# A change to a kernel

A Trainium2 kernel in Tile. Each change is traced through the code before it is run; then its result is given, and at the end why.

## The inputs

From the reference program:

~~~python
D_MODEL = 1024
BATCH = 1
SEQ = 256
DEPTH = 2
HEAD_DIM = 64
D_MIX = D_MODEL
N_HEADS_A = 4
N_HEADS_B = 4
N_HEADS_C = D_MIX // HEAD_DIM - N_HEADS_A - N_HEADS_B
ROPE_DIM = HEAD_DIM // 4
ROPE_THETA = 500000.0
MOBA_BLOCK = 256
MOBA_TOPK = 3
DSA_TOPK = 256
IDX_HEADS = 8
IDX_DIM = 64
Q_BLOCK = 128
D_FF = 2816
N_MOD = 9
RMS_EPS = 1e-6
NEG = -1e30
SPLIT_SIZES = (N_HEADS_A * HEAD_DIM, N_HEADS_A * HEAD_DIM, N_HEADS_A * HEAD_DIM,
               N_HEADS_B * HEAD_DIM, N_HEADS_B * HEAD_DIM, N_HEADS_B * HEAD_DIM,
               IDX_HEADS * IDX_DIM, IDX_DIM, IDX_HEADS,
               N_HEADS_C * HEAD_DIM, N_HEADS_C * HEAD_DIM, N_HEADS_C * HEAD_DIM)
D_IN = sum(SPLIT_SIZES)
DEPTH_2 = 4
N_MIXERS = 3
N_A = (DEPTH_2 + 2) // 3
N_B = (DEPTH_2 + 1) // 3
N_C = DEPTH_2 // 3
EPS = 1e-6
CONV_W = 4
N_MEM = 256
M_D_INNER = 2 * D_MODEL
M_HEAD_DIM = 64
M_HEADS = M_D_INNER // M_HEAD_DIM
M_GROUPS = 8
M_STATE = 128
M_IN = M_D_INNER + M_CONV_DIM + M_HEADS
def setup_inputs(seed=0):
    out = dict(first_inputs(seed))
    for name, value in second_inputs(seed + 1).items():
        if name != "x":
            out[name + "_2"] = value
    return out
def setup_inputs(seed=0):
    import zlib
    import numpy as np
    out = dict(_drawn_inputs(seed))
    spreads = {}
    factors = {'qk_g': 8.0,
     'out_g': 3.321,
     'ln_xattn_2': 8.0,
     'ln_mem_2': 8.0,
     'ln_ffn_2': 2.743,
     'm_conv_b_2': 6.522,
     'm_d_2': 4.96,
     'm_norm_w_2': 3.453,
     'h_lower_bounds_2': 8.0,
     'h_norm_w_2': 7.475,
     'g_a_log_2': 2.693,
     'g_norm_w_2': 8.0,
     'f_conv_b_2': 8.0}
    for name, (base, spread) in spreads.items():
        noise = np.random.default_rng([zlib.crc32(name.encode()), seed]).standard_normal(out[name].shape)
        drawn = base * np.exp(spread * noise) if base else spread * noise
        out[name] = __import__('jax').numpy.asarray(drawn.astype(out[name].dtype))
    for name, factor in factors.items():
        out[name] = (out[name] * factor).astype(out[name].dtype)
    return out
~~~

## The kernel

This version passes the check below. Parts that the changes do not touch are left out, as marked.

~~~python
from contextlib import ExitStack, contextmanager
import numpy as np
import concourse.bass as bass
import concourse.tile as tile
from concourse import mybir
F32 = mybir.dt.float32
F32R = mybir.dt.float32r
BF16 = mybir.dt.bfloat16
AF = mybir.ActivationFunctionType
OP = mybir.AluOpType
AX = mybir.AxisListType
PSUM = bass.MemoryType.PSUM
P = 128
T = 256
D = 1024
KC = D // P
# ... lines 17 to 34 left out
def _consts():
    i = np.arange(P)
    r, c = i[:, None], i[None, :]
    same = (r // 64) == (c // 64)
# ... lines 39 to 48 left out
    f = np.concatenate([np.asarray(m[k], np.float32) for k in CONSTS], axis=1)
    pos = np.arange(T, dtype=np.float32)
    inv = np.float32(500000.0) ** (-np.arange(0, 16, 2, dtype=np.float32) / np.float32(16))
    ang = pos[:, None] * inv[None, :].astype(np.float32)
    cos, sin = np.cos(ang).astype(np.float32), np.sin(ang).astype(np.float32)
    rope = np.concatenate([cos, cos, -sin, sin], axis=1).reshape(2, P, 32)
    rope = np.ascontiguousarray(rope.transpose(1, 0, 2)).reshape(P, 64)
    return np.ascontiguousarray(np.concatenate([f, rope], axis=1))
def _prepare(i):
    i = {k: np.ascontiguousarray(np.asarray(v)) for k, v in i.items()}
    def cols(a):
        return a.reshape(-1, P).T
    def pad(a):
        out = np.zeros((a.shape[0], P), a.dtype)
        out[:, : a.shape[1]] = a
        return out.T
    def pad32(a):
        out = np.zeros((a.shape[0], P), a.dtype)
        out[:, 32 : 32 + a.shape[1]] = a
        return out.T
    def up(w, order=None):
        lead, n = w.shape[:-2], w.shape[-1]
        w = w.reshape(-1, KC, P, n // P, P)
        if order is not None:
            w = w[:, :, :, order]
        nb = w.shape[3]
        w = w.reshape(-1, KC, P, nb // 2, 2 * P).transpose(0, 3, 2, 1, 4)
        return np.ascontiguousarray(w).reshape(*lead, nb // 2, P, KC * 2 * P)
    def down(w):
        lead, k = w.shape[:-2], w.shape[-2]
        w = w.reshape(-1, k // 256, 2, P, D).transpose(0, 1, 3, 2, 4)
        return np.ascontiguousarray(w).reshape(*lead, k // 256, P, 2 * D)
    def wide(w):
        lead, n = w.shape[:-2], w.shape[-1]
        w = w.reshape(-1, 2, 4, P, n).transpose(0, 1, 3, 2, 4)
        return np.ascontiguousarray(w).reshape(*lead, 2, P, 4 * n)
    def flat(w):
        lead, n = w.shape[:-2], w.shape[-1]
        w = w.reshape(-1, KC, P, n).transpose(0, 2, 1, 3)
        return np.ascontiguousarray(w).reshape(*lead, P, KC * n)
    o = {}
    o["xT"] = np.ascontiguousarray(i["x"][0].T.reshape(KC, P, T).transpose(1, 0, 2)).reshape(P, KC * T)
    o["memT"] = np.ascontiguousarray(i["mem_2"][0].T.reshape(KC, P, T).transpose(1, 0, 2)).reshape(P, KC * T)
    vec = {
# ... lines 93 to 96 left out
        "m_d": cols(np.repeat(i["m_d_2"], 64, axis=1)), "m_norm_w": cols(i["m_norm_w_2"]),
# ... lines 98 to 101 left out
    o["cols"] = np.ascontiguousarray(np.concatenate([vec[k] for k, _ in COLS], axis=1))
    assert o["cols"].shape == (P, NCOL)
    o["consts"] = _consts()
    o["qkg"] = np.ascontiguousarray(np.broadcast_to(i["qk_g"].reshape(1, -1), (P, DEPTH * 4 * 64)))
    w = i["w_ada"].reshape(DEPTH, D, 36, 2, P)
    o["ada"] = np.ascontiguousarray(w.transpose(0, 2, 4, 3, 1)).reshape(DEPTH, 36, P, 2 * D)
    o["crow"] = np.ascontiguousarray(np.broadcast_to(i["c"].reshape(1, D), (P, D)))
    o["w1"], o["w3"], o["w2"] = up(i["ffn_w1"]), up(i["ffn_w3"]), down(i["ffn_w2"])
    w = i["w_in"]
    seg = lambda a, b: w[..., a:b]
    o["wix1"] = wide(np.concatenate([seg(1536, 1792), seg(2112, 2120)], axis=-1))
    o["wix2"] = wide(np.concatenate([seg(1792, 2048), seg(2048, 2112)], axis=-1))
    o["wtok"] = up(np.concatenate([seg(0, 1536), seg(3144, 3656)], axis=-1))
    o["wqkc"] = up(seg(2120, 3144), [0, 4, 1, 5, 2, 6, 3, 7])
    o["wout"] = down(i["w_out"])
    o["xq"], o["xo"] = up(i["xa_q_2"]), down(i["xa_o_2"])
    w = i["xa_kv_2"]
    o["xk"] = up(w[..., :D])
    o["xv"] = up(w[..., D:])
    pad128 = lambda w: np.concatenate([w, np.zeros((*w.shape[:-1], P - w.shape[-1]), w.dtype)], axis=-1)
    w = i["m_in_w_2"]
    order = [b for g in range(8) for b in (16 + 2 * g, 17 + 2 * g, 32 + g, 40 + g, 2 * g, 2 * g + 1)]
    o["min"] = up(w[..., : 48 * P], order)
# ... lines 125 to 133 stand in the diff
    o["gin"] = up(w[..., : 48 * P], order)
    z16 = np.zeros((*w.shape[:-1], 16), w.dtype)
    o["gab"] = flat(pad128(np.concatenate([w[..., 6144:6160], z16, w[..., 6160:6176]], axis=-1)))
    o["gout"] = down(i["g_out_w_2"])
    w = i["f_up_2"]
    o["fg"], o["fu"], o["fd"] = up(w[..., :FF]), up(w[..., FF:]), down(i["f_down_2"])
    return o
def _shape_like(prepared):
    return {k: v.shape for k, v in prepared.items()}
class Normed:
    def __init__(self, net, e, sums, cols=False, out=None):
        self.net, self.e, self.sums, self.cols, self.out, self.r, self.then = net, e, sums, cols, out, None, None
    def finish(self):
        self.r = self.net.rstd(self.sums, self.cols, self.out)
        if self.then is not None:
            self.then()
class Net:
    def __init__(self, tc, a, out):
# ... lines 152 to 159 left out
        self.ps = pool("ps", 2, space=PSUM)
        self.dp = pool("dram", 1, space=bass.MemoryType.DRAM)
        self.side = []
        self.pieces, self.share, self.first, self.r0 = 2, 0, False, None
# ... lines 164 to 169 left out
        before = self.tp
# ... lines 171 to 177 left out
    def t(self, shape, tag, dtype=F32, bufs=None, pool=None):
        pool = pool or self.tp
        k = {} if bufs is None else {"bufs": bufs}
        return pool.tile(list(shape), dtype, tag=tag, name=self.name(tag), **k)
    def bank(self, tag, bufs):
        return self.ps.tile([P, 512], F32, tag=tag, name=self.name(tag), bufs=bufs)
    def acc_bank(self):
        return self.bank("acc", 4)
    def up_bank(self):
        return self.bank("up", 2)
    def ms_bank(self):
# ... lines 189 to 192 left out
    def split(self, src, hi, lo, engine=None):
        a = self.nc.scalar.activation(hi, src, AF.Copy)
        return a, (engine or self.nc.vector).tensor_tensor(lo, src, hi.bitcast(F32), op=OP.subtract)
    def slab(self, src, n=2048):
        w = self.t([P, 2048], "w", pool=self.wp)[:, :n]
        if not self.first:
            self.nc.sync.dma_start(w, src)
        hi = self.t([P, 2048], "wh", F32R, pool=self.sp)[:, :n]
        lo = self.t([P, 2048], "wl", F32R, pool=self.sp)[:, :n]
        m = n // self.pieces
        for k in range(0, n, m):
            if self.first:
                self.nc.sync.dma_start(w[:, k : k + m], src[:, k : k + m])
            e = self.nc.gpsimd if n - k <= self.share * m else self.nc.vector
            s = self.split(w[:, k : k + m], hi[:, k : k + m], lo[:, k : k + m], e)
# ... lines 208 to 211 left out
        return hi, lo
    def up_slab(self, src):
        h, l = self.slab(src)
        return h.rearrange("p (k n) -> p k n", k=KC), l.rearrange("p (k n) -> p k n", k=KC)
    def down_slab(self, src):
        h, l = self.slab(src)
        return h.rearrange("p (k n) -> p k n", k=2), l.rearrange("p (k n) -> p k n", k=2)
    def mm(self, out, lhsT, rhs, start, stop):
        self.link(self.nc.tensor.matmul(out, lhsT=lhsT, rhs=rhs, start=start, stop=stop, skip_group_check=True))
# ... lines 221 to 225 left out
    def chained(self):
        before, self.chain = self.chain, True
        yield
        self.chain = before
    def mm3(self, out, a, b, start, stop):
        self.mm(out, a[0], b[0], start, False)
        self.mm(out, a[0], b[1], False, False)
        self.mm(out, a[1], b[0], False, stop)
    def transpose(self, out, src, n=P):
        self.link(self.nc.tensor.transpose(out, src, self.ident[:n, :n]))
    def rsqrt(self, out, src, scale):
        self.act(out, src, AF.Ln, bias=self.eps, scale=scale)
        self.act(out, out, AF.Exp, scale=-0.5)
# ... lines 239 to 241 left out
        nc.vector.tensor_scalar(v, src, scale, EPS, op0=OP.mult, op1=OP.add)
# ... lines 243 to 261 left out
    def silu(self, out, src, bias=0.0):
        self.act(out, src, AF.Silu, bias=bias)
# ... lines 264 to 286 left out
        self.one = c.tile([P, 1], F32, name="one")
# ... lines 288 to 328 left out
        self.pieces = 2
# ... lines 330 to 347 left out
        for _ in range(n):
# ... lines 349 to 403 left out
    def parts_of(self, x, gain, eh, el, sums=True):
        nc, q = self.nc, None
        for n in range(KC):
            g = gain[:, n : n + 1]
            hi = eh[:, n, :T]
# ... lines 409 to 446 left out
    def scale(self, out, ps, r):
        n = out.shape[1]
        self.nc.vector.tensor_tensor(
            out, ps.rearrange("p (b t) -> p b t", b=n), r[:, :T].unsqueeze(1).to_broadcast([P, n, T]), op=OP.mult
        )
    def project(self, src, n, tag, bufs=2, bank=None):
        w = self.up_slab(src)
        ps = (bank or self.up_bank)()
        self.up_pair([ps[:, :T], ps[:, T:]], w, n)
        y = self.t([P, 2, T], tag, bufs=bufs)
        self.scale(y, ps, n.r)
        return y
    def accs(self):
        b = [self.acc_bank() for _ in range(4)]
        return [b[n // 2][:, (n % 2) * T : (n % 2 + 1) * T] for n in range(8)]
    def down_step(self, acc, w, j, g, first, last, banks=range(4)):
        for n in [2 * b + k for b in banks for k in range(2)]:
            c = slice(n * P, (n + 1) * P)
            self.mm3(acc[n], (w[0][:, j, c], w[1][:, j, c]), g, first and n % 2 == 0, last)
    def down_pair(self, acc, w, g, first, last):
        for banks in [range(b, b + 1) for b in range(4)] if last else [range(4)]:
            for j in range(2):
                self.down_step(acc, w, j, g(j), first and j == 0, last and j == 1, banks)
    def up_block(self, out, w, j, h, first, last=True):
        c = slice(j * P, (j + 1) * P)
        for k in range(KC):
            self.mm3(out, (w[0][:, k, c], w[1][:, k, c]), (h[0][:, k], h[1][:, k]), first and k == 0, last and k == KC - 1)
    def up_pair(self, out, w, n):
        if n.r is not None:
            for j in range(2):
                self.up_block(out[j], w, j, n.e, j == 0 or out[0].shape[-1] > T)
            return
        for high in (True, False):
            for k in range(KC):
                for j in range(2):
                    c = slice(j * P, (j + 1) * P)
                    if high:
                        self.mm(out[j], w[0][:, k, c], n.e[0][:, k], k == 0 and (j == 0 or out[0].shape[-1] > T), False)
                        self.mm(out[j], w[1][:, k, c], n.e[0][:, k], False, False)
                    else:
                        self.mm(out[j], w[0][:, k, c], n.e[1][:, k], False, k == KC - 1)
                if not high and k == 3:
                    with self.chained():
                        n.finish()
    def split_act(self, g, tag="g"):
        hi = self.t([P, T], tag + "h", F32R)
        lo = self.t([P, T], tag + "l", F32R)
        self.split(g, hi, lo)
        return hi, lo
    def residual(self, acc, gate=None):
        for n in range(8):
            if gate is None:
                self.nc.vector.tensor_tensor(self.x[:, n], acc[n], self.x[:, n], op=OP.add)
            else:
                self.nc.vector.scalar_tensor_tensor(
                    self.x[:, n], acc[n], gate[:, n : n + 1], self.x[:, n], op0=OP.mult, op1=OP.add
                )
    def glu(self, part, down, side):
        ns = FF // 256
        prev = acc = None
        def step(s, g):
            w = self.down_slab(down[s])
            self.down_pair(acc, w, lambda j: [x[:, j * T : (j + 1) * T] for x in g], s == 0, s == ns - 1)
        for s in range(ns):
            g = self.t([P, 2, T], "g")
            part(s, g)
            gs = [self.t([P, 512], "g" + x, F32R) for x in "hl"]
            self.split(g.rearrange("p b t -> p (b t)"), *gs)
            if s == 0:
                acc = self.accs()
            else:
                step(s - 1, prev)
            prev = gs
            side(s)
        step(ns - 1, prev)
        return acc
    def swiglu(self, l, i):
# ... lines 524 to 526 left out
        def part(s, g):
            s1 = self.t([P, 2, T], "s1")
            if s == 0:
                ps = [self.acc_bank() for _ in range(4)]
                for k, x in enumerate((w1, w3)):
                    w = self.up_slab(x[0])
                    self.up_pair([b[:, : T + 2] for b in ps[2 * k : 2 * k + 2]], w, e)
# ... lines 534 to 536 left out
                for j in range(4):
                    self.scale(y[:, j : j + 1], ps[j][:, :T], e.r)
                    nc.vector.tensor_copy(c[:, j : j + 1], ps[j][:, T : T + 1])
                for j in range(2):
                    self.silu(s1[:, j], y[:, j], c[:, j : j + 1])
                    nc.vector.scalar_tensor_tensor(
                        g[:, j], y[:, 2 + j], c[:, 2 + j : 3 + j], s1[:, j], op0=OP.add, op1=OP.mult
                    )
                return
            ps = []
            for x in (w1, w3):
                w = self.up_slab(x[s])
                ps.append(self.up_bank())
                self.up_block(ps[-1][:, :T], w, 0, h, True)
                self.up_block(ps[-1][:, T:], w, 1, h, False)
            ps = [x.rearrange("p (b t) -> p b t", b=2) for x in ps]
            self.silu(s1, ps[0])
            nc.vector.tensor_tensor(g, ps[1], s1, op=OP.mult)
        acc = self.glu(part, a["w2"][l, i], lambda s: self.run_side(1 + s % 2))
        self.residual(acc, self.mod_gate(l, 2 * i, 0.5))
    def proj_tokens(self, name, l, n, h):
        return self.proj_tokens_from(self.a[name][l], n, h)
# ... lines 559 to 567 stand in the diff
            c = slice(t * P, (t + 1) * P)
            for k in range(4):
                kk = 4 * q + k
                self.mm3(ps[t], (h[0][:, kk, c], h[1][:, kk, c]), (wh[:, k], wl[:, k]), kk == 0, kk == KC - 1)
    def rotate(self, q, t=None):
        nc = self.nc
        if t is not None:
            q = q.unsqueeze(1)
        z, n = q.shape[1:3]
        ro = self.rope if t is None else self.rope[:, t : t + 1]
        bc = lambda a, b: ro[:, :, a:b].unsqueeze(2).to_broadcast([P, z, n, b - a])
        u = self.t([P, 8, 16], "ropeu")[:, : z * n].rearrange("p (z n) d -> p z n d", z=z)
        v = self.t([P, 8, 16], "ropev")[:, : z * n].rearrange("p (z n) d -> p z n d", z=z)
        nc.vector.tensor_tensor(u, q[:, :, :, 0:16], bc(0, 16), op=OP.mult)
        nc.vector.tensor_tensor(v[:, :, :, 0:8], q[:, :, :, 8:16], bc(16, 24), op=OP.mult)
        nc.vector.tensor_tensor(v[:, :, :, 8:16], q[:, :, :, 0:8], bc(24, 32), op=OP.mult)
        nc.vector.tensor_tensor(q[:, :, :, 0:16], u, v, op=OP.add)
    def tok_slab(self, l, n, h, out):
        ps = self.up_bank()
        self.proj_pair(ps, self.up_slab(self.a["wtok"][l, n]), h)
        self.nc.scalar.activation(out, ps.rearrange("p (t n) -> p t n", t=2), AF.Copy)
    def qk_heads(self, l, n, k, h, dst):
# ... lines 590 to 595 left out
        nc.vector.tensor_reduce(ss, sq.rearrange("p t (h d) -> p (t h) d", d=64), axis=AX.X, op=OP.add)
# ... lines 597 to 603 left out
        tr = self.acc_bank()
        for b in range(2):
            for t in range(2):
                c = (2 * b + t) * P
                self.transpose(tr[:, c : c + P], q[:, t, b * P : (b + 1) * P])
        nc.scalar.activation(dst, tr.rearrange("p (b t) -> p b t", b=2), AF.Copy)
    def indexer(self, l, h):
# ... lines 611 to 614 left out
        for part in range(2):
            ps = self.proj_tokens(("wix1", "wix2")[part], l, (264, 320)[part], h)
            for t in range(2):
                n = 4 + 2 * part
                q = self.t([P, 6, 64], "qi")
                nc.scalar.activation(
                    q[:, 0 : 4 + part], ps[t][:, 0 : 64 * (4 + part)].rearrange("p (h d) -> p h d", d=64), AF.Copy
                )
                if part == 0:
                    nc.scalar.activation(wi[:, t], ps[t][:, 256:264], AF.Copy)
                else:
                    nc.scalar.activation(q[:, 5], ps[t][:, 256:320], AF.Copy)
                self.rotate(q[:, :n], t)
                tr = self.ms_bank()
                qf = q.rearrange("p h d -> p (h d)")
                for b in range(2 + part):
                    self.transpose(tr[:, b * P : (b + 1) * P], qf[:, b * P : (b + 1) * P])
                nc.scalar.activation(
                    qiT[:, 2 * part : 2 * part + 2, t * P : (t + 1) * P],
                    tr[:, 0 : 2 * P].rearrange("p (b t) -> p b t", b=2), AF.Copy,
                )
                if part:
                    nc.scalar.activation(kiT[:, t * P : (t + 1) * P], tr[:, 2 * P : 3 * P], AF.Copy)
        sc = self.t([P, 384], "isc", bufs=1)
        for j in range(8):
            o = 64 * (j % 2)
            lg = self.acc_bank()
# ... lines 642 to 645 left out
            for t, s in enumerate((slice(0, 128), slice(128, 384))):
                if j == 0:
                    nc.vector.tensor_scalar(sc[:, s], r[:, s], wi[:, t, j : j + 1], None, op0=OP.mult)
                else:
                    nc.vector.scalar_tensor_tensor(
                        sc[:, s], r[:, s], wi[:, t, j : j + 1], sc[:, s], op0=OP.mult, op1=OP.add
                    )
        bias = self.t([P, 384], "selb", BF16, bufs=1)
        for t, s in enumerate((slice(0, 128), slice(128, 384))):
# ... lines 655 to 659 left out
            for _ in range(8):
# ... lines 661 to 668 left out
    def softmax_head(self, qk, j, v, out, bias=None):
# ... lines 670 to 696 left out
        tr = s
# ... lines 698 to 713 left out
        self.act(e, e, AF.Exp, scale=-1.0)
# ... lines 715 to 726 left out
        ps = bank[:, :T]
# ... lines 728 to 736 left out
    def attention(self, l):
# ... lines 738 to 740 left out
        for p in range(2):
            w = self.up_slab(a["wqkc"][l, p])
            q = self.t([P, 2, T], "qkc")
            c = self.t([P, 2], "qkcs")
            ps = [self.acc_bank() for _ in range(2)]
            self.up_pair([b[:, : T + 2] for b in ps], w, e)
            for j in range(2):
                self.scale(q[:, j : j + 1], ps[j][:, :T], e.r)
                nc.vector.tensor_copy(c[:, j : j + 1], ps[j][:, T : T + 1])
                nc.gpsimd.tensor_scalar(q[:, j], q[:, j], c[:, j : j + 1], (0.125, 1.0)[j], op0=OP.add, op1=OP.mult)
            qkc.append(q)
# ... lines 752 to 754 left out
    def attention_heads(self, l, h, qkc):
# ... lines 756 to 760 left out
        for z in range(2):
# ... lines 762 to 770 left out
            for p in range(2):
                o = self.ms_bank()
                for j in range(2):
                    hd = 2 * p + j
                    self.softmax_head(
                        qk, hd, v[:, :, hd * 64 : hd * 64 + 64], o[64 * j : 64 * j + 64, :T], bias if z else None
                    )
                self.head_norm(o, l, 2 * z + p, oh, ol)
        for p in range(4):
            if p < 2:
                q = qkc[p]
            else:
                w = self.up_slab(a["wqkc"][l, p])
                qk = self.up_bank()
                self.up_block(qk[:, :T], w, 0, h, True)
                self.up_block(qk[:, T:], w, 1, h, False)
                q = self.t([P, 2, T], "qkd")
                nc.scalar.activation(q[:, 0], qk[:, :T], AF.Copy, scale=0.125)
                nc.scalar.activation(q[:, 1], qk[:, T:], AF.Copy)
            o = self.ms_bank()
            for j in range(2):
                hd = 2 * p + j
                r = slice(64 * j, 64 * j + 64)
                self.stick_head(q[r, 0], q[r, 1], vc[:, :, hd * 64 : hd * 64 + 64], o[r, :T])
            self.head_norm(o, l, 4 + p, oh, ol)
            self.run_side(2)
        self.out_proj(a["wout"][l], oh, ol, 4, self.mod_gate(l, 1, 1.0))
    def mem_load(self):
        m = self.t([P, KC, T], "mem", bufs=1)
        src = self.a["memT"].rearrange("p (k t) -> p k t", k=KC)
        for k in range(0, KC, 2):
            self.nc.sync.dma_start(m[:, k : k + 2], src[:, k : k + 2])
        return m
    def kv(self, i, m=None):
        nc, a = self.nc, self.a
        e = [self.t([P, KC, T], "m" + k, F32R, bufs=b) for k, b in (("h", 2), ("l", 1))]
        m = self.mem_load() if m is None else m
        n = Normed(self, e, self.parts_of(m, self.col("ln_mem", 8 * i, 8), *e, self.memr is None), True, self.memr_tile)
        n.r = self.memr
        for s in range(4):
            w = self.up_slab(a["xk"][i, s])
            ps = self.up_bank()
            self.up_pair([ps[:, :T], ps[:, T:]], w, n)
            self.memr = r = n.r
            k = self.t([P, 2, T], "kvo")
            self.scale(k, ps, r)
            nc.sync.dma_start(self.keys[i][:, s * 512 : (s + 1) * 512], k.rearrange("p b t -> p (b t)"))
            yield
        for s in range(4):
            ps = self.up_bank()
            self.proj_pair(ps, self.up_slab(a["xv"][i, s]), e)
            v = self.t([P, 2, T], "kvo")
            for t in range(2):
                nc.scalar.activation(v[:, t], ps[:, t * T : (t + 1) * T], AF.Copy, scale=r[:, T + t : T + t + 1])
            nc.sync.dma_start(self.values[i].rearrange("p (t d) -> p t d", t=2)[:, :, s * T : (s + 1) * T], v)
# ... lines 826 to 837 stand in the diff
        v = self.t([P, 2, D], "vm", bufs=1)
        nc.sync.dma_start(kT, self.keys[i].rearrange("p (k t) -> p k t", k=KC))
        nc.sync.dma_start(v, self.values[i].rearrange("p (t d) -> p t d", t=2))
        n = self.norm(self.col("ln_xattn", 8 * i, 8))
        oh = self.t([P, 8, T], "xoh", F32R, bufs=1)
        ol = self.t([P, 8, T], "xol", F32R, bufs=1)
        self.pieces = 4
        with self.chained():
            heads = [self.cross_head(hd, kT, v, n, a["xq"][i, hd], oh, ol) for hd in range(4)]
            def go(*hs):
                for h in hs:
                    next(heads[h], None)
            go(0, 0, 1, 1, 0, 2, 2, 0, 1, 3, 0, 3, 1, 2)
            acc = self.accs()
            w = [self.down_slab(a["xo"][i, s]) for s in range(2)]
            def down(s, j):
                self.down_step(acc, w[s], j, (oh[:, 2 * s + j], ol[:, 2 * s + j]), s == 0 and j == 0, False)
# ... lines 855 to 862 left out
            w.append(self.down_slab(a["xo"][i, 2]))
# ... lines 864 to 866 left out
            w = self.down_slab(a["xo"][i, 3])
            self.down_pair(acc, w, lambda j: (oh[:, 6 + j], ol[:, 6 + j]), False, True)
            self.residual(acc)
        self.pieces = 2
    def cross_head(self, hd, kT, v, n, src, oh, ol):
        nc = self.nc
        kv = []
        for x, tag in ((kT[:, 2 * hd : 2 * hd + 2], "xk"), (v[:, :, hd * T : (hd + 1) * T], "xv")):
            hi, lo = (self.t([P, 2, T], tag + k, F32R) for k in "hl")
            nc.scalar.activation(hi, x, AF.Copy)
            nc.gpsimd.tensor_tensor(lo, x, hi.bitcast(F32), op=OP.subtract)
            kv.append((hi, lo))
        (kh, kl), (vh, vl) = kv
        w = self.up_slab(src)
        ps = self.up_bank()
        if n.r is None:
            self.up_pair([ps[:, :T], ps[:, T:]], w, n)
            yield
        else:
            self.up_block(ps[:, :T], w, 0, n.e, True)
            yield
            self.up_block(ps[:, T:], w, 1, n.e, False)
        q = self.t([P, 2, T], "xq")
        self.scale(q, ps, n.r)
# ... lines 891 to 893 left out
        bank = (self.acc_bank if hd < 2 else self.up_bank)()
        s = bank.rearrange("p (t m) -> p t m", t=2)
        for t in range(2):
            c = slice(t * P, (t + 1) * P)
            for b in range(2):
                self.mm3(
# ... lines 900 to 903 left out
        nc.vector.tensor_reduce(m, s, axis=AX.X, op=OP.max)
# ... lines 905 to 908 left out
        for t in range(2):
            self.act(e[:, t], s[:, t], AF.Exp, bias=nm[:, t : t + 1], scale=0.0625, accum_out=l[:, t : t + 1])
# ... lines 911 to 921 left out
        o = self.ms_bank()
        for b in range(2):
            c = slice(b * P, (b + 1) * P)
            for mb in range(2):
                self.mm3(
# ... lines 927 to 929 left out
        k = slice(2 * hd, 2 * hd + 2)
        self.split(o.rearrange("p (b t) -> p b t", b=2), oh[:, k], ol[:, k])
    def softplus(self, out, v, bias, n, tag):
# ... lines 933 to 936 left out
        self.act(e, e, AF.Exp, scale=-1.0)
        self.act(e, e, AF.Ln, bias=self.one[:n])
        nc.vector.scalar_tensor_tensor(out, out, 0.0, e, op0=OP.max, op1=OP.add)
    def mamba(self, i):
# ... lines 941 to 944 left out
        ps = self.up_bank()[:, :T]
# ... lines 946 to 954 left out
        tr = self.ms_bank()
# ... lines 956 to 968 left out
        at = self.t([32, T], "mat", bufs=1)
# ... lines 970 to 976 left out
        yh = self.t([P, 16, T], "myh", F32R, bufs=1)
        yl = self.t([P, 16, T], "myl", F32R, bufs=1)
# ... lines 979 to 981 left out
        with self.chained():
            for g in range(8):
                u = []
                steps = self.mamba_group(ia, g, v, tail, dk, ns, ad, mask, yh, yl)
                for k in range(3):
                    if g < 7:
                        u.append(self.mamba_project(ia, g + 1, k, n))
                    r = next(steps)
                v, tail = u, r
        tail()
        self.out_proj(a["mout"][ia], yh, yl, 8)
    def out_proj(self, w, gh, gl, n, gate=None):
        acc = self.accs()
        for s in range(n):
            ws = self.down_slab(w[s])
            self.down_pair(acc, ws, lambda j: (gh[:, 2 * s + j], gl[:, 2 * s + j]), s == 0, s == n - 1)
        self.residual(acc, gate)
    def mamba_project(self, ia, g, k, n):
        y = self.project(self.a["min"][ia, 3 * g + k], n, ("mps", "mps", "mz")[k], bank=(self.up_bank, self.acc_bank)[k % 2])
# ... lines 1001 to 1009 left out
    def mamba_group(self, ia, g, v, tail, dk, ns, ad, mask, yh, yl):
# ... lines 1011 to 1014 left out
        for y in v:
            self.silu(y, y)
        tr = self.ms_bank()
        for t in range(2):
            for b in range(2):
                k = t * 256 + b * P
                self.transpose(tr[:, k : k + P], x[:, b, t * P : (t + 1) * P])
        xd = self.t([P, 2, 4, 64], "mxd")
        nc.vector.tensor_tensor(
            xd, tr.rearrange("p (t h d) -> p t h d", t=2, h=4),
            dk[:, :, 4 * g : 4 * g + 4].unsqueeze(3).to_broadcast([P, 2, 4, 64]), op=OP.mult,
        )
        cb = self.ms_bank()
# ... lines 1028 to 1031 left out
        if tail is not None:
            tail()
        y = self.t([P, 2, T], "my")
        yp = self.acc_bank()
        ms = []
        for k in range(4):
            hd = 4 * g + k
            m = self.t([P, 384], "mm", bufs=4)
            nc.vector.tensor_scalar(m[:, :T], d[:, k], ns[:, 0, hd : hd + 1], 0.0, op0=OP.add, op1=OP.min)
            nc.vector.tensor_scalar(m[:, T:], d[:, k, P:], ns[:, 1, hd : hd + 1], 0.0, op0=OP.add, op1=OP.min)
            self.act(m, m, AF.Exp)
            nc.vector.tensor_tensor(m, m, cbs, op=OP.mult)
            ms.append(m)
# ... lines 1045 to 1054 left out
        nc.vector.tensor_tensor(y, yp.rearrange("p (b t) -> p b t", b=2), x, op=OP.add)
# ... lines 1056 to 1058 left out
        nc.gpsimd.tensor_tensor(sq[:, 0], sq[:, 0], sq[:, 1], op=OP.add)
        def finish():
            ss = self.ms_bank()[:, :T]
            self.mm(ss, self.ones, sq[:, 0], True, True)
            r = self.t([P, T], "rstd", pool=self.hp, bufs=2)
            self.rsqrt(r, ss, 1.0 / 256)
            for b in range(2):
                f = self.t([P, T], "hy", pool=self.hp, bufs=2)
                k = 2 * g + b
                nc.vector.scalar_tensor_tensor(
                    f, y[:, b], self.col("m_norm_w", ia * 16 + k), r, op0=OP.mult, op1=OP.mult
                )
                self.split(f, yh[:, k], yl[:, k])
        yield finish
    def hgrn(self, i):
        nc, a = self.nc, self.a
        n = self.norm(self.col("ln_mix", 8 * i, 8), True)
        lbs = self.col("h_lb", 0, 32).rearrange("p (l n) -> p l n", l=DEPTH2)
        mx = self.t([P, 8], "lbm", bufs=1)
        nc.vector.tensor_tensor(mx, lbs[:, 0], lbs[:, 1], op=OP.max)
        for l in range(2, DEPTH2):
            nc.vector.tensor_tensor(mx, mx, lbs[:, l], op=OP.max)
        le = self.t([P, DEPTH2, 8], "lbe", bufs=1)
        nc.vector.tensor_tensor(le, lbs, mx.unsqueeze(1).to_broadcast([P, DEPTH2, 8]), op=OP.subtract)
        self.act(le, le, AF.Exp)
        den = self.t([P, 8], "lbd", bufs=1)
        nc.vector.tensor_reduce(den, le.rearrange("p l n -> p n l"), axis=AX.X, op=OP.add)
        nc.vector.reciprocal(den, den)
        lb = self.t([P, 8], "lb", bufs=1)
        nc.vector.tensor_reduce(lb, le[:, 1 : i + 1].rearrange("p l n -> p n l"), axis=AX.X, op=OP.add)
# ... lines 1089 to 1122 stand in the diff
        self.act(n2, e, AF.Ln, bias=self.one)
# ... lines 1124 to 1139 stand in the diff
        g4 = gc.rearrange("p (h c t) -> p h c t", h=2, t=64)
        n4 = n1.rearrange("p (h c t) -> p h c t", h=2, t=64)
        nc.vector.tensor_copy(r, g4[:, :, 0:3, 63])
# ... lines 1143 to 1168 stand in the diff
            self.mm(am[:, c], ks[:, c], qs[:, c], False, True)
        att = zeroed[:, 0].rearrange("p (h t s) -> p h t s", h=2, t=2)
# ... lines 1171 to 1213 stand in the diff
        d = {
            "pt": self.t([P, 32, P], "gpt", bufs=1),
            "gk": self.t([P, 2, 48], "ggk", bufs=1),
            "beta": self.t([P, 2, 16], "gbeta", bufs=1),
            "bend": self.t([P, 16], "gbend", bufs=1),
            "eg": self.t([P, 32], "geg", bufs=1),
            "rec": self.dp.tile([8, P, 8, P], F32, name="grec"),
        }
        self.pieces = 4
        with self.chained(), self.phase("gvalues"):
            self.gp = self.tp
            vt, z = {}, {}
            keys = [self.gdn_key(n, h, d) for n in range(8)]
            values = [self.gdn_value(n, h, vt, z) for n in range(16)]
            half = self.gdn_halves(keys, values)
            with self.phase("gkeys"):
                self.share = 1
                gates = self.gdn_gates(h, d)
                turns = {1: [gates], 4: [gates], 5: [gates]}
                for n in range(0, 8, 2):
                    for k, g in ((6, n), (6, n + 1), (8, n), (9, n + 1)):
                        turns.setdefault(2 * n + k, []).append(keys[g])
                for k in range(22):
                    next(half)
                    for g in turns.get(k, []):
                        next(g, None)
            self.share = 3
            with self.phase("gsolve"):
                for k, _ in enumerate(self.gdn_solve(d)):
                    if k % 2:
                        next(half)
                for _ in range(6):
                    next(half)
            self.share = 1
            with self.phase("gcombine"):
                pool = self.tp
                groups = [self.gdn_combine(d, q, pool) for q in range(8)]
                for _ in range(5):
                    for q in groups[:4]:
                        next(q)
                    next(half, None)
                for _ in half:
                    pass
                with self.phase("gheads"):
                    acc, w, y = None, None, {}
                    heads = [self.gdn_head(n, vt, z, d, y) for n in range(16)]
                    for k in range(39):
                        for n in range(max(0, (k - 4) // 2), min(15, k // 2) + 1):
                            next(heads[n], None)
                        if k < 5:
                            for q in groups[4:]:
                                next(q)
                        if k >= 7:
                            n, q = divmod(k - 7, 2)
                            if k == 7:
                                acc = self.accs()
                            if q == 0 and n % 2 == 0:
                                w = self.down_slab(a["gout"][0, n // 2])
                            self.down_step(acc, w, n % 2, y[n], n == 0, n == 15, range(2 * q, 2 * q + 2))
                    self.residual(acc)
        self.pieces, self.share = 2, 0
    def gdn_halves(self, keys, values):
        turned = []
        for g in (keys, values):
            for n in range(0, len(g), 2):
                a, b = g[n : n + 2]
                next(a)
                yield
                next(a)
                yield
                next(b)
                for x in turned:
                    next(x, None)
                yield
                next(b)
                next(a)
                next(b)
                turned = [a, b] if g is values else []
                yield
        for x in turned:
            next(x, None)
        yield
    def gdn_project(self, src, h):
        w = self.up_slab(src)
        ps = self.up_bank()
        if h.r is None:
            self.up_pair([ps[:, :T], ps[:, T:]], w, h)
            yield
        else:
            self.up_block(ps[:, :T], w, 0, h.e, True)
            yield
            self.up_block(ps[:, T:], w, 1, h.e, False)
        y = self.t([P, 2, T], "gpr", pool=self.gp)
        self.scale(y, ps, h.r)
        return y
    def gdn_gates(self, h, d):
        nc = self.nc
        w = [x.rearrange("p (k n) -> p k n", k=KC) for x in self.slab(self.a["gab"][0], KC * P)]
        ps = self.up_bank()[:, :T]
# ... lines 1313 to 1319 left out
        self.act(e, e, AF.Exp, scale=-1.0)
# ... lines 1321 to 1326 left out
        tr = self.ms_bank()
# ... lines 1328 to 1333 left out
        nc.vector.tensor_scalar(beta, beta, 1e35, 1.0, op0=OP.min, op1=OP.add)
# ... lines 1335 to 1342 left out
    def gdn_key(self, n, h, d):
# ... lines 1344 to 1363 left out
        hd = slice(2 * n, 2 * n + 2)
# ... lines 1365 to 1381 left out
        tr = self.ms_bank()
# ... lines 1383 to 1427 left out
    def gdn_combine(self, d, q, pool):
# ... lines 1429 to 1434 left out
        at = self.t([P, 4, P], "gat", bufs=4, pool=pool)
# ... lines 1436 to 1440 left out
        pairs = [(blk(2 * z), blk(2 * z + 1)) for z in range(2)]
# ... lines 1442 to 1444 left out
        for _, rj in pairs:
# ... lines 1446 to 1457 left out
        lo, up = slice(0, 64), slice(64, 128)
# ... lines 1459 to 1467 left out
    def gdn_value(self, n, h, vt, zs):
# ... lines 1469 to 1477 left out
        tr = self.ms_bank()[:, :T]
# ... lines 1479 to 1483 left out
    def gdn_head(self, n, vts, zs, d, out):
# ... lines 1485 to 1490 left out
        att, q1 = rec[:, 2 * (n % 2) : 2 * (n % 2) + 2], rec[:, 4 + n % 2]
# ... lines 1492 to 1504 left out
        st = self.t([P, P], "gst")
# ... lines 1506 to 1527 left out
    def conv(self, ps, name, k0, width, nblk, blk, out, bias=None):
# ... lines 1529 to 1538 left out
    def conv_glu(self, i, more=False):
        a = self.a
        n = self.norm(self.col("ln_ffn", 8 * i, 8))
        def part(s, g):
            gate = self.project(a["fg"][i, s], n, "fgs")
            up = self.project(a["fu"][i, s], n, "fus")
# ... lines 1545 to 1627 left out
~~~

## The check

Each version is built for the chip and then run in the instruction-level simulator with its race detector on. The run must end, and the outputs must be finite and agree with the reference within bounds. A version can fail by a data race, a semaphore race, a deadlock, NaN or inf, wrong values, a read of memory that it has not written, or a refusal by the build. The simulator fills memory that was never written with NaN and refuses most reads of bytes that still belong to an earlier tile. Tile gives a tile its slot at its first write; tiles of one tag take their slots in the order in which the code first writes them, while other ready work may be reordered; a deadlock over slots is found when the kernel is built. The race detector takes semaphore waits and drains, with what follows from them, as order. Queue order serves between TensorE's matmuls and transposes, except in the row-tile case below; on another engine it does not order a compute instruction's write after an earlier compute instruction's read, whatever the distance. It also counts as data races, when nothing orders them, two engines on one PSUM bank and 32-partition quadrant, reads included; two matmuls from different row tiles of one tiling mode into one bank and quadrant; and two Pool instructions in which different Q7 cores both read or both write the same 16 partitions, the cores being counted from each operand's start partition. A wait on an engine's compute instruction covers its earlier compute instructions. Most reads of SBUF or PSUM bytes last written under another tensor's name are refused, padding included.

## Change 1, to the kernel above

~~~diff
--- before.py
+++ after.py
@@ -125,9 +125,8 @@
     o["mdt"] = flat(pad128(w[..., 48 * P :]))
     o["mout"] = down(i["m_out_w_2"])
     w = i["h_in_w_2"]
-    order = [b for p in range(4) for b in (8 + 2 * p, 9 + 2 * p, 2 * p, 2 * p + 1, 24 + 2 * p, 25 + 2 * p)]
+    order = [8 * k + 2 * p + j for p in range(4) for k in (1, 0, 3, 2) for j in range(2)]
     o["hin"] = up(w, order)
-    o["hi"] = np.ascontiguousarray(np.stack([wide(w[..., 2 * D + 512 * n : 2 * D + 512 * n + 512]) for n in range(2)], axis=1))
     o["hout"] = down(i["h_out_w_2"])
     w = i["g_in_w_2"]
     order = [b for n in range(8) for b in (8 + n, n)] + [b for n in range(16) for b in (16 + n, 32 + n)]
@@ -559,9 +558,9 @@
     def proj_tokens_from(self, src, n, h):
         ps = [self.up_bank()[:, :n] for _ in range(2)]
         for q in range(2):
-            self.proj_half(ps, src, n, h, q)
+            self.wide_half(ps, src, n, h, q)
         return ps
-    def proj_half(self, ps, src, n, h, q):
+    def wide_half(self, ps, src, n, h, q):
         w = self.slab(src[q], 4 * n)
         wh, wl = (v.rearrange("p (k n) -> p k n", k=4) for v in w)
         for t in range(2):
@@ -826,12 +825,14 @@
             yield
     def proj_pair(self, ps, w, h):
         for t in range(2):
-            c = slice(t * P, (t + 1) * P)
-            for k in range(KC):
-                self.mm3(
-                    ps[:, t * T : (t + 1) * T], (h[0][:, k, c], h[1][:, k, c]), (w[0][:, k], w[1][:, k]),
-                    t == 0 and k == 0, k == KC - 1,
-                )
+            self.proj_half(ps, w, h, t)
+    def proj_half(self, ps, w, h, t):
+        c = slice(t * P, (t + 1) * P)
+        for k in range(KC):
+            self.mm3(
+                ps[:, t * T : (t + 1) * T], (h[0][:, k, c], h[1][:, k, c]), (w[0][:, k], w[1][:, k]),
+                t == 0 and k == 0, k == KC - 1,
+            )
     def cross(self, i):
         nc, a = self.nc, self.a
         kT = self.t([P, KC, T], "kT", bufs=1)
@@ -1089,34 +1090,56 @@
         nc.vector.tensor_tensor(lb, lb, den, op=OP.mult)
         ln1 = self.t([P, 8], "lbn", bufs=1)
         self.act(ln1, lb, AF.Ln, bias=self.one, scale=-1.0)
-        v = self.t([P, 2, D], "hv", bufs=1)
-        for k in range(2):
-            ps = self.proj_tokens_from(a["hi"][0, k], 512, n.e)
-            if k == 0:
-                n.finish()
-            for t in range(2):
-                nc.scalar.activation(
-                    v[:, t, 512 * k : 512 * k + 512], ps[t], AF.Copy, scale=n.r[:, T + t : T + t + 1]
-                )
-        att = []
-        for k in range(2):
-            z = self.t([P, 4, 512], f"hz{k}", bufs=1)
-            nc.gpsimd.memset(z, 0.0)
-            att.append(z)
+        zeroed = self.t([P, 4, 512], "hz", bufs=1)
+        nc.gpsimd.memset(zeroed, 0.0)
         yh = self.t([P, 8, T], "hyh", F32R, bufs=1)
         yl = self.t([P, 8, T], "hyl", F32R, bufs=1)
-        for p in range(4):
-            self.hgrn_pair(p, n, lb, ln1, v, att[p % 2], yh, yl)
-        self.out_proj(a["hout"][0], yh, yl, 4)
-    def hgrn_pair(self, p, n, lb, ln1, v, zeroed, yh, yl):
+        self.pieces, self.share = 4, 1
+        with self.chained():
+            pairs = [self.hgrn_pair(p, n, lb, ln1, zeroed, yh, yl) for p in range(4)]
+            turns = {}
+            for p in range(4):
+                for k in (3, 4, 6, 7, 8, 10, 11):
+                    turns.setdefault(8 * p + k, []).append(pairs[p])
+            acc = w = None
+            for k in range(40):
+                if k < 32:
+                    next(pairs[k // 8])
+                else:
+                    s, j = divmod(k - 32, 2)
+                    if k == 32:
+                        acc = self.accs()
+                    if j == 0:
+                        w = self.down_slab(a["hout"][0, s])
+                    if s < 3:
+                        self.down_step(acc, w, j, (yh[:, 2 * s + j], yl[:, 2 * s + j]), k == 32, False)
+                    elif j:
+                        self.down_pair(acc, w, lambda j: (yh[:, 2 * s + j], yl[:, 2 * s + j]), False, True)
+                for g in turns.get(k, []):
+                    next(g)
+            self.residual(acc)
+        self.pieces, self.share = 2, 0
+    def hgrn_project(self, src, n, tag, bufs):
+        w = self.up_slab(src)
+        ps = self.up_bank()
+        if n.r is None:
+            self.up_pair([ps[:, :T], ps[:, T:]], w, n)
+            yield
+        else:
+            self.up_block(ps[:, :T], w, 0, n.e, True)
+            yield
+            self.up_block(ps[:, T:], w, 1, n.e, False)
+        y = self.t([P, 2, T], tag, bufs=bufs)
+        self.scale(y, ps, n.r)
+        return y.rearrange("p b t -> p (b t)")
+    def hgrn_pair(self, p, n, lb, ln1, zeroed, yh, yl):
         nc, a = self.nc, self.a
-        two = lambda x: x.rearrange("p (h t) -> p h t", h=2)
-        proj = lambda s, tag, bufs=2: self.project(a["hin"][0, 3 * p + s], n, tag, bufs).rearrange("p b t -> p (b t)")
-        f = proj(0, "hf", 1)
-        e = self.t([P, 512], "he")
+        src = lambda k: a["hin"][0, 4 * p + k]
+        f = yield from self.hgrn_project(src(0), n, "hf", 1)
+        e = self.t([P, 512], "he", bufs=1)
         self.act(e, f, AF.Exp, scale=-1.0)
-        nc.gpsimd.tensor_scalar(e, e, 1e35, 0.0, op0=OP.min, op1=OP.max)
-        n1, n2 = self.t([P, 512], "hn1"), self.t([P, 512], "hn2")
+        nc.vector.tensor_scalar(e, e, 1e35, 0.0, op0=OP.min, op1=OP.max)
+        n1, n2 = self.t([P, 512], "hn1", bufs=1), self.t([P, 512], "hn2", bufs=1)
         for j in range(2):
             s = slice(j * T, (j + 1) * T)
             self.act(n1[:, s], e[:, s], AF.Ln, bias=self.one, scale=lb[:, 2 * p + j : 2 * p + j + 1])
@@ -1124,16 +1147,23 @@
         nc.vector.tensor_tensor(n1, n1, n2, op=OP.subtract)
         u = n2
         nc.vector.scalar_tensor_tensor(u, f, -1.0, n2, op0=OP.mult, op1=OP.subtract)
+        yield
+        qc = yield from self.hgrn_project(src(1), n, "hqc", 2)
+        yield
         tr = self.ms_bank()
         for b in range(4):
             self.transpose(tr[:, b * P : (b + 1) * P], n1[:, b * P : (b + 1) * P])
-        lt = self.t([P, 512], "hlt")
+        lt = self.t([P, 512], "hlt", bufs=1)
         nc.scalar.activation(lt, tr, AF.Copy)
+        yield
+        gs = self.hgrn_project(src(2), n, "hg", 2)
+        next(gs)
+        yield
         gc = self.acc_bank()
         for b in range(4):
             c = slice(b * P, (b + 1) * P)
             self.mm(gc[:, c], lt[:, c], self.ctri64, b == 0, True)
-        e1 = self.t([P, 512], "he1")
+        e1 = self.t([P, 512], "he1", bufs=1)
         self.act(e1, gc, AF.Exp)
         nc.vector.tensor_tensor(u, u, gc, op=OP.subtract)
         r = self.t([P, 2, 3], "hr")
@@ -1143,26 +1173,40 @@
         nc.vector.tensor_tensor(r, r, g4[:, :, 1:4, 0], op=OP.subtract)
         nc.vector.tensor_tensor(r, r, n4[:, :, 1:4, 0], op=OP.add)
         self.act(r, r, AF.Exp)
-        kc = self.t([P, 512], "hkc")
+        kc = self.t([P, 512], "hkc", bufs=1)
         for j in range(2):
             s = slice(j * T, (j + 1) * T)
             self.act(kc[:, s], u[:, s], AF.Exp, bias=ln1[:, 2 * p + j : 2 * p + j + 1])
-        qc = proj(1, "hqc")
+        yield
+        try:
+            next(gs)
+        except StopIteration as x:
+            gs = x.value
         self.silu(qc, qc)
+        self.silu(gs, gs)
         nc.vector.scalar_tensor_tensor(qc, qc, 128**-0.5, e1, op0=OP.mult, op1=OP.mult)
-        gs = proj(2, "hg")
-        self.silu(gs, gs)
+        yield
+        w = self.up_slab(src(3))
+        ps = self.up_bank()
+        self.proj_half(ps, w, n.e, 0)
+        yield
         tr = self.ms_bank()
         for b in range(4):
             self.transpose(tr[:, b * P : (b + 1) * P], kc[:, b * P : (b + 1) * P])
-        kt = self.t([P, 2, 2, P], "hkt")
-        nc.vector.tensor_copy(kt, tr.rearrange("p (h t k) -> p h t k", h=2, t=2))
-        am = self.acc_bank()
+        kt = self.t([P, 2, 2, P], "hkt", bufs=1)
+        nc.scalar.activation(kt, tr.rearrange("p (h t k) -> p h t k", h=2, t=2), AF.Copy)
         kf, ks, qs = (zeroed[:, 1 + k] for k in range(3))
         half = lambda x, k: x.rearrange("p (c z s) -> p c z s", z=2, s=32)[:, :, k]
         nc.vector.tensor_copy(half(kf, 0), half(kc, 0))
         nc.vector.tensor_copy(half(ks, 1), half(kc, 1))
         nc.vector.tensor_copy(half(qs, 1), half(qc, 1))
+        yield
+        self.proj_half(ps, w, n.e, 1)
+        v = self.t([P, 2, T], "hv")
+        for t in range(2):
+            nc.scalar.activation(v[:, t], ps[:, t * T : (t + 1) * T], AF.Copy, scale=n.r[:, T + t : T + t + 1])
+        yield
+        am = (self.acc_bank if p < 3 else self.up_bank)()
         for b in range(4):
             c = slice(b * P, (b + 1) * P)
             self.mm(am[:, c], kf[:, c], qc[:, c], b == 0, False)
@@ -1171,43 +1215,48 @@
         mask = self.tri64.bitcast(mybir.dt.uint32)
         for b in range(4):
             nc.vector.copy_predicated(att[:, b // 2, b % 2], mask, am[:, b * P : (b + 1) * P])
-        o = self.acc_bank()
+        yield
+        ups = [(self.acc_bank if p < 3 else self.ms_bank)() for _ in range(2)]
+        up = [x.rearrange("p (h v) -> p h v", h=2) for x in (ups[0][:, :T], ups[0][:, T:], ups[1][:, :T])]
+        for c in range(3):
+            rows = slice(64 * (c % 2), 64 * (c % 2) + 64)
+            for j in range(2):
+                self.mm(up[c][:, j], kt[rows, j, c // 2], v[rows, c // 2, j * P : (j + 1) * P], j == 0 and c != 1, True)
+        o = (self.acc_bank if p < 3 else self.up_bank)()
         for j in range(2):
-            hd = 2 * p + j
             for t in range(2):
                 self.mm(
-                    o[:, j * T + t * P : j * T + (t + 1) * P], v[:, t, hd * P : (hd + 1) * P], att[:, j, t],
+                    o[:, j * T + t * P : j * T + (t + 1) * P], v[:, t, j * P : (j + 1) * P], att[:, j, t],
                     j == 0 and t == 0, False,
                 )
-        st = None
+        st = []
         for c in range(3):
-            rows = slice(64 * (c % 2), 64 * (c % 2) + 64)
-            up = self.acc_bank()[:, :256].rearrange("p (h v) -> p h v", h=2)
-            for j in range(2):
-                hd = 2 * p + j
-                self.mm(up[:, j], kt[rows, j, c // 2], v[rows, c // 2, hd * P : (hd + 1) * P], j == 0, True)
-            s = self.t([P, 2, P], "hs")
+            s = self.t([P, 2, P], "hs", bufs=3)
             rb = r[:, :, c : c + 1].to_broadcast([P, 2, P])
-            if st is None:
-                nc.vector.tensor_tensor(s, up, rb, op=OP.mult)
+            if c == 0:
+                nc.vector.tensor_tensor(s, up[c], rb, op=OP.mult)
             else:
-                nc.vector.tensor_tensor(s, up, st, op=OP.add)
-                nc.gpsimd.tensor_tensor(s, s, rb, op=OP.mult)
-            st = s
+                nc.vector.tensor_tensor(s, up[c], st[-1], op=OP.add)
+                nc.vector.tensor_tensor(s, s, rb, op=OP.mult)
+            st.append(s)
+        yield
+        for c in range(3):
             for j in range(2):
                 k = j * T + (c + 1) * 64
-                self.mm(o[:, k : k + 64], s[:, j], qc[:, k : k + 64], False, c == 2)
+                self.mm(o[:, k : k + 64], st[c][:, j], qc[:, k : k + 64], False, c == 2)
         sq = self.t([P, 2, T], "nsq", pool=self.hp, bufs=2).rearrange("p b t -> p (b t)")
         nc.scalar.activation(sq, o, AF.Square)
+        yield
         ss = self.ms_bank()
         self.mm(ss, self.ones, sq, True, True)
-        rs = self.t([P, 512], "hrs")
+        rs = self.t([P, 512], "hrs", bufs=1)
         self.rsqrt(rs, ss, 1.0 / P)
         y = rs
         nc.vector.scalar_tensor_tensor(y, o, self.col("h_norm_w"), rs, op0=OP.mult, op1=OP.mult)
         nc.gpsimd.tensor_tensor(y, y, gs, op=OP.mult)
         k = slice(2 * p, 2 * p + 2)
         self.split(y.rearrange("p (h t) -> p h t", h=2), yh[:, k], yl[:, k])
+        yield
     def gdn(self, i):
         nc, a = self.nc, self.a
         h = self.norm(self.col("ln_mix", 8 * i, 8))
~~~

### Trace

1. Hunks in order.
- `_prepare`: `order` for `hin` now has 32 blocks and the `hi` array is dropped.
- `proj_half` is renamed `wide_half`, with its caller in `proj_tokens_from`.
- `proj_pair` is split into a new per-token-half `proj_half`.
- `hgrn`: the v projection goes; one `hz` replaces two; `pieces, share = 4, 1`; generators `pairs`, dictionary `turns`, 40 trips, and `hout` accumulated inside the loop.
- `hgrn_project` is a generator with one yield.
- `hgrn_pair` becomes a generator: many tags go to `bufs=1`, `kt` is evacuated by ScalarE, `hv` is per pair, `am`, `ups` and `o` take banks by `p`, three updates share two `ups` banks, and `hs` has 3 slots.

2. Weight order. `8 * k + 2 * p + j` with k in (1, 0, 3, 2): for p=0 the blocks are 8,9 / 0,1 / 24,25 / 16,17. The old list gave f at 8+2p, q at 2p and g at 24+2p; v began at column 2*D, which is block 16. `up` groups two blocks, giving 16 slabs, and `src(k)` reads `4 * p + k`, at most 15. Each slab is the one its consumer expects.

3. Names. `proj_tokens_from` calls `wide_half(ps, src, n, h, q)` with the old body. `proj_pair` calls `proj_half(ps, w, h, t)` for t=0,1; `t == 0 and k == 0` still starts only the first half. The printed lines show no other caller of the old `proj_half`.

4. Do the generators get the right number of steps? Yields in `hgrn_pair`: f project 1, after u 2, qc project 3, after qc 4, lt 5, after `next(gs)` 6, kc 7, silu 8, first v half 9, copies 10, v 11, att 12, states 13, square 14, end 15. The driver gives pair p eight calls at 8p..8p+7 and seven turns at offsets 3,4,6,7,8,10,11: fifteen. No call meets an uncaught StopIteration; the second `next(gs)` is caught and its value kept.

5. Timeline for pair p: offsets 0,1,2 run steps 1,2,3; offset 3 runs 4 and 5; 4 runs 6 and 7; 5 runs 8; 6 runs 9 and 10; 7 runs 11 and 12; 8 runs 13; 10 runs 14; 11 runs 15. Pair 3 ends at trip 35. `yh[:, 6:8]` is consumed at trip 39, and pair 2 ends at 27, before slab s=2 at trip 36. Every yh/yl read follows its write in code order.

6. Could a `bufs=1` tag make a cycle? `hn1` is written at step 2 and last read through `n4` in step 7 (offset 4); the next pair writes at offset 9. `hf` and `he` live inside step 2, `hlt` from 5 to 7, `he1` from 7 to 8, `hkc` from 7 to 10, and `hkt` from 10 to 13 (offset 8, next write at 14). `hqc` and `hg` overlap the next pair's but have two slots. The `hs` trio is written in step 13, read in step 14, and next written at offset 16. None needs its successor to proceed.

7. PSUM slots. `up`: ps of f, q, g and v are open one at a time, then for p=3 `am` and `o`, two at most. `acc`: gc closes in step 7 and am in step 12; ups take two and `o` one at offset 8; `o` closes at offset 11, before the next gc at 12. At trip 32 `accs()` takes all four: pair 2's o closed at 27 and pair 3's gc at 28, and pair 3 uses `up` and `ms` instead. `ms`: two for ups at trip 32, released by VectorE in the same step, then ss at 35. No slot deadlock appears.

8. First normalisation. With `n.r is None`, `up_pair` calls `n.finish()` at k==3 of the low pass, before `self.scale(y, ps, n.r)`; the T+t columns that v reads come from `norm(..., True)`. Later projections take the other branch. The rstd body is left out.

9. The single `hz`. The memset zeros all four planes. kf gets half 0, ks and qs half 1, the same columns for every pair, and att only the masked positions. The previous pair's last att read is at offset 8, the next write into `hz` at offset 14. Untouched halves remain zero, so sharing keeps the values.

10. The state updates in step 13. `up` is built as `ups[0][:, :T], ups[0][:, T:], ups[1][:, :T]`. By hand: c=0 has rows 0:64 and writes columns 0–255 of ups[0]; c=1 has rows 64:128 and writes columns 256–511 of ups[0]; c=2 has rows 0:64 and writes ups[1]. Are the accumulate bits right? Start is true at c=0 j=0, clearing the 2 KiB bank; c=0 j=1 and both c=1 matmuls meet clear bits and overwrite; c=2 j=0 starts its own bank. In program order the sums are right.

11. Is that order enough? `kt[rows, j, c // 2]` and `v[rows, ...]` start at partition 0 for c=0 and at 64 for c=1, with K=64. The Trainium skill's TensorE page takes the row tile from the operands' start partition, so c=0 sits in row tile 0 and c=1 in row tile 64 of the same tiling mode. Both write 128 output partitions, all four quadrants, of one bank. The skill's PSUM page says different row tiles may not access one PSUM bank at the same time, that software must synchronise them, and that two such writes into one bank × quadrant raise a collision. Disjoint columns do not help.

12. Does anything separate them? The neighbours on TensorE are c=0 j=1 followed directly by c=1 j=0. Both depend on the same kt and v writers, so c=1 has no further semaphore to wait on. The reader `tensor_tensor(s, up[c], ...)` comes after all six matmuls. `chained()` only concerns issue order as far as printed (the body of `link` is left out), and queue order does not serve across row tiles. The removed code took `self.acc_bank()` for each c, so each row tile had its own bank. The conflict occurs for every p, in acc banks for p<3 and ms banks for p=3.

13. Remaining places. ScalarE reading PSUM into `kt` is legal, and GpSimd work (`y * gs`, slab pieces) stays in SBUF. In `down_pair` at s=3, both j run per bank with first False and last True, while trip 38 only loads w. Nothing else closes badly.

14. Weighing: slots, step counts and values hold by the printed lines, so the build and the arithmetic should survive. The c=0 and c=1 update matmuls, from row tiles 0 and 64 into the shared `ups[0]`, are unordered on every schedule. The forecast is a data race as a PSUM bank conflict, first in pair 0's step 13.

Verdict before the run: it fails with a data race (chance of passing: 5 in 100).

### Result

The version failed with a data race.

~~~text
PsumBankConflict: PSUM bank conflict (core 0): PE WRITE(acc2359_20140) and the earlier PE WRITE(acc2359_20140) both use PSUM bank 4, partitions 0-31, and nothing orders them: the earlier instruction is PE instruction #13701 and engine PE is only synchronized with PE instructions through #13667. PSUM collision: two Tensor Engine matmuls from different row tiles (stationary operands at SBUF partitions 0 and 64, tiling mode 64x128) write the same PSUM bank quadrant (partitions 0-127 and 0-127) without ordering. The PE array runs different row tiles of one tiling mode concurrently; on trn2 this is NRT error 1004 (PSUM_COLLISION) at 4 or more fp32 columns per matmul and silently wrong sums at 1-2 columns.
Prior Instruction I-20143 :  PE Matmult out=[dt.float32@acc2359_20140_set+128:[[512, 128], [1, 128]]] in=[dt.float32@hv2353_20087_set+128:[[512, 64], [1, 128]], dt.float32@hkt2352_20058_set+256:[[512, 64], [1, 128]]] start_tensor_calc=False stop_tensor_calc=True tile_size=(64, 128) tile_position=(0, 0) 
Current Instruction I-20144 :  PE Matmult out=[dt.float32@acc2359_20140_set+256:[[512, 128], [1, 128]]] in=[dt.float32@hv2353_20087_set+32768:[[512, 64], [1, 128]], dt.float32@hkt2352_20058_set+32768:[[512, 64], [1, 128]]] start_tensor_calc=False stop_tensor_calc=True tile_size=(64, 128) tile_position=(64, 0) 
~~~

## Trying a fix

Steps 10 to 12 found it. I-20143 is the c=0, j=1 update (row tile 0, columns 128 to 255 of `acc2359_20140`); I-20144 is c=1, j=0 (row tile 64, columns 256 to 383). The repair pairs c=0 with c=2, both row tile 0, and gives c=1 its own bank with its own start.

~~~diff
--- before.py
+++ after.py
@@ -1218,9 +1218,9 @@
         yield
         ups = [(self.acc_bank if p < 3 else self.ms_bank)() for _ in range(2)]
-        up = [x.rearrange("p (h v) -> p h v", h=2) for x in (ups[0][:, :T], ups[0][:, T:], ups[1][:, :T])]
+        up = [x.rearrange("p (h v) -> p h v", h=2) for x in (ups[0][:, :T], ups[1][:, :T], ups[0][:, T:])]
         for c in range(3):
             rows = slice(64 * (c % 2), 64 * (c % 2) + 64)
             for j in range(2):
-                self.mm(up[c][:, j], kt[rows, j, c // 2], v[rows, c // 2, j * P : (j + 1) * P], j == 0 and c != 1, True)
+                self.mm(up[c][:, j], kt[rows, j, c // 2], v[rows, c // 2, j * P : (j + 1) * P], j == 0 and c < 2, True)
         o = (self.acc_bank if p < 3 else self.up_bank)()
         for j in range(2):
~~~

`ups[0]` now receives only row tile 0 and `ups[1]` only row tile 64, so no bank has writers from two row tiles. c=0 starts `ups[0]`, and c=2 meets clear bits in columns 256 to 511 and overwrites; c=1 starts `ups[1]`. The count of banks and the places where they are taken stay as they were. The remaining risk is a second fault that the first hid, later in the pairs or in left-out lines; a pass is likely. Chance of passing: 90 in 100.

The patched version passed the check.

The pass confirms that with `ups[0]` written only from row tile 0 and `ups[1]` only from row tile 64, the check finds no conflict, and that the start flags give right sums; it was not run on a chip. The patch cures the fault by placement and writes no wait in the code. It gives up nothing of the change: three updates still share two banks. The printed lines show no other place to mend.

## Why change 1 failed

The deciding rule stands in the Trainium skill's PSUM page and in the message: two TensorE writes from different row tiles of one tiling mode may not reach one bank and quadrant without ordering, and disjoint columns do not help. Before the change, each c took its own `self.acc_bank()`, so no bank tile was written from both row tiles.

A chip would be harmed: the message gives error 1004 at 4 or more fp32 columns, and each matmul here writes 128 (this kernel on a chip: not run).

The trace in hindsight. The forecast was right, by the right cause. Step 11 decided it, reading the row tiles from start partitions 0 and 64; step 12 named the exact neighbouring pair, c=0 j=1 then c=1 j=0.

Step 6 is false at "`hqc` and `hg` overlap the next pair's". In code order `hqc` lives from offset 3 to 10 and is next written at 11; `hg` lives from 5 to 11 and is next written at 13.

The result settles step 12's doubt about the unprinted body of `link`: no order came from it. That every p conflicts is not run; the message names an acc bank, so p is below 3, likely 0. Steps 7 and 8 rested partly on left-out bodies, `ms_bank` and `rstd`; the pass of the patched version bears out that no slot deadlock or wrong value lay behind the conflict.

To carry over. When matmuls whose operands start at different partitions with K below 128 are packed into one PSUM bank, check the row tile of each write and not only its columns and start flags: writes from different row tiles of one tiling mode that reach the same quadrants need separate banks, or a wait or an explicit drain between them.
